# A change to a kernel

A Trainium2 kernel in raw Bass. Each change is traced through the code before it is run; then its result is given, and at the end why.

## The inputs

From the reference program:

~~~python
D_MODEL = 2048
BATCH = 1
SEQ = 256
DEPTH = 1
SSM_EXPAND = 2
D_INNER = SSM_EXPAND * D_MODEL
SSM_HEAD_DIM = 64
SSM_HEADS = D_INNER // SSM_HEAD_DIM
SSM_GROUPS = 8
SSM_STATE = 128
SSM_CONV = 4
SSM_CHUNK = 128
SSM_GN = SSM_GROUPS * SSM_STATE
SSM_CONV_DIM = D_INNER + 2 * SSM_GN
ATTN_HEADS = 32
ATTN_KV_HEADS = 4
ATTN_HEAD_DIM = 64
ATTN_GROUP = ATTN_HEADS // ATTN_KV_HEADS
ATTN_WIDTH = ATTN_HEADS * ATTN_HEAD_DIM
KV_WIDTH = ATTN_KV_HEADS * ATTN_HEAD_DIM
WINDOW = 128
N_BRANCH = 2
D_FF = 5632
FFN_CONV = 3
NORM_EPS = 1e-5
IN_SPLITS = (D_INNER, D_INNER + SSM_CONV_DIM, D_INNER + SSM_CONV_DIM + SSM_HEADS,
             D_INNER + SSM_CONV_DIM + SSM_HEADS + ATTN_WIDTH,
             D_INNER + SSM_CONV_DIM + SSM_HEADS + ATTN_WIDTH + KV_WIDTH,
             D_INNER + SSM_CONV_DIM + SSM_HEADS + ATTN_WIDTH + 2 * KV_WIDTH)
IN_PROJ_DIM = D_INNER + SSM_CONV_DIM + SSM_HEADS + ATTN_WIDTH + 2 * KV_WIDTH + N_BRANCH * D_MODEL
def setup_inputs(seed: int = 0) -> dict:
    key = jax.random.key(seed)
    ks = jax.random.split(key, 20)
    f32 = jnp.float32
    L = DEPTH
    def nrm(k, shape, scale):
        return jax.random.normal(k, shape, f32) * scale
    dt0 = jnp.exp(jax.random.uniform(ks[5], (L, SSM_HEADS), f32, np.log(1e-3), np.log(1e-1)))
    dt_bias = dt0 + jnp.log(-jnp.expm1(-dt0))
    return {
        'x': nrm(ks[0], (BATCH, SEQ, D_MODEL), 1.0),
        'attn_norm_w': 1.0 + nrm(ks[1], (L, D_MODEL), 0.02),
        'w_in': nrm(ks[2], (L, D_MODEL, IN_PROJ_DIM), D_MODEL ** -0.5),
        'ssm_conv_w': nrm(ks[3], (L, SSM_CONV, SSM_CONV_DIM), SSM_CONV ** -0.5),
        'ssm_conv_b': nrm(ks[4], (L, SSM_CONV_DIM), 0.02),
        'dt_bias': dt_bias,
        'a_log': jnp.log(jax.random.uniform(ks[6], (L, SSM_HEADS), f32, 1.0, 16.0)),
        'd_skip': 1.0 + nrm(ks[7], (L, SSM_HEADS), 0.02),
        'ssm_norm_w': 1.0 + nrm(ks[8], (L, D_INNER), 0.02),
        'attn_sinks': nrm(ks[9], (L, ATTN_HEADS), 0.5),
        'w_ssm_out': nrm(ks[10], (L, D_INNER, D_MODEL), D_INNER ** -0.5),
        'w_attn_out': nrm(ks[11], (L, ATTN_WIDTH, D_MODEL), ATTN_WIDTH ** -0.5),
        'w_o': nrm(ks[12], (L, D_MODEL, D_MODEL), D_MODEL ** -0.5),
        'ffn_norm_w': 1.0 + nrm(ks[13], (L, D_MODEL), 0.02),
        'w_ffn_in': nrm(ks[14], (L, D_MODEL, 2 * D_FF), D_MODEL ** -0.5),
        'ffn_conv_w': nrm(ks[15], (L, FFN_CONV, D_FF), FFN_CONV ** -0.5),
        'ffn_conv_b': nrm(ks[16], (L, D_FF), 0.02),
        'w_ffn_out': nrm(ks[17], (L, D_FF, D_MODEL), D_FF ** -0.5),
        'final_norm_w': 1.0 + nrm(ks[18], (D_MODEL,), 0.02),
    }
def setup_inputs(seed=0):
    import zlib
    import numpy as np
    out = dict(_drawn_inputs(seed))
    spreads = {}
    factors = {'attn_norm_w': 3.119,
     'ssm_conv_b': 3.874,
     'd_skip': 64.0,
     'ssm_norm_w': 5.382,
     'attn_sinks': 12.249,
     'ffn_norm_w': 3.886,
     'ffn_conv_b': 5.672,
     'final_norm_w': 8.07}
    for name, (base, spread) in spreads.items():
        noise = np.random.default_rng([zlib.crc32(name.encode()), seed]).standard_normal(out[name].shape)
        drawn = base * np.exp(spread * noise) if base else spread * noise
        out[name] = __import__('jax').numpy.asarray(drawn.astype(out[name].dtype))
    for name, factor in factors.items():
        out[name] = (out[name] * factor).astype(out[name].dtype)
    return out
~~~

## The kernel

This version passes the check below. Parts that the changes do not touch are left out, as marked.

~~~python
from contextlib import ExitStack
import concourse.bass as bass
from concourse import mybir
F32 = mybir.dt.float32
F32R = mybir.dt.float32r
ALU = mybir.AluOpType
ACT = mybir.ActivationFunctionType
AX = mybir.AxisListType
ds = bass.ds
P = 128
SEQ = 256
TT = SEQ // P
# ... lines 13 to 15 left out
SH, HD = 64, 64
G, NS = 8, 128
HG = SH // G
GW = DI // G
AH, KVH = 32, 4
# ... lines 21 to 69 left out
def build(nc, x, params, w_in, w_ssm, w_attn, w_o, w_fi, w_fo, fnorm, out):
# ... lines 71 to 74 left out
    with ExitStack() as ctx:
# ... lines 76 to 89 left out
        ident, top = place("ident", [P, P], top)
# ... lines 91 to 99 left out
        KB, NA, NSM = 1024, 48, DI // P
# ... lines 101 to 109 left out
        lg, a = place("lg", [P, 4, 2, 3 * P], region + 80 * KB)
        kcur, a = place("kcur", [P, SEQ], a)
        vcur, a = place("vcur", [P, TT, HD], a)
# ... lines 113 to 119 left out
        pT, a = place("pT", [P, 2, 2 * 3 * P], a)
# ... lines 121 to 141 left out
        triu = masks[:, 0, :]
        strict, a = place("strict", [P, P], a)
# ... lines 144 to 162 left out
        ps = ctx.enter_context(nc.psum_tensor("ps", [P, 8, 512], F32))
        A, B, M = 0, 2, 4
        def quarter_turned(i):
            if i == 3:
                return ps[:, M:M + 4, 0:SEQ]
            if i == 2:
                return acts[:, KD + 8:KD + 12, :]
            return ps[:, M + 2 * i:M + 2 * i + 2, :].rearrange("p b (c n) -> p (b c) n", c=2)
        def sem(name):
            return ctx.enter_context(nc.semaphore(name))
        raw_landed = [sem(f"raw_landed{i}") for i in range(SLOTS)]
        hi_ready, lo_ready, unit_used = sem("hi_ready"), sem("lo_ready"), sem("unit_used")
        pair_free = {A: sem("pair_a_free"), B: sem("pair_b_free")}
        x_landed = [sem(f"x_landed{j}") for j in range(4)]
        h1_landed = [sem(f"h1_landed{t}") for t in range(TT)]
        norm_landed, par_landed, fw_landed = sem("norm_landed"), sem("par_landed"), sem("fw_landed")
        ident_ready, consts_ready, squares_done = sem("ident_ready"), sem("consts_ready"), sem("squares_done")
        mean_ready, rstd_ready = sem("mean_ready"), sem("rstd_ready")
        panel_added, rb_ready, rt_turned = sem("panel_added"), sem("rb_ready"), sem("rt_turned")
        panel_turned = sem("panel_turned")
        norm_turned, uh_ready, u_ready = sem("norm_turned"), sem("uh_ready"), sem("u_ready")
        dt_abs, dt_exp, dt_done, dt_turned, dtt_ready = (sem("dt_abs"), sem("dt_exp"), sem("dt_done"),
                                                         sem("dt_turned"), sem("dtt_ready"))
        cum_done, acol_ready, cum_stored = sem("cum_done"), sem("acol_ready"), sem("cum_stored")
        k_turned, kdup_ready, k_cur, v_cur = sem("k_turned"), sem("kdup_ready"), sem("k_cur"), sem("v_cur")
        q_scaled = sem("q_scaled")
# ... lines 189 to 195 stand in the diff
        y_done, y_skipped, y_gated, y_squared = sem("y_done"), sem("y_skipped"), sem("y_gated"), sem("y_squared")
        y_summed, y_meaned, y_mean_ready, y_rstd = sem("y_summed"), sem("y_meaned"), sem("y_mean_ready"), sem("y_rstd")
        y_spread, y_rt, y_kept = sem("y_spread"), sem("y_rt"), sem("y_kept")
        ah_ready, al_ready = sem("ah_ready"), sem("al_ready")
        half_kept, cs_ready = sem("second_half_kept"), sem("cs_ready")
        sgs_ready, sga_ready = sem("sgs_ready"), sem("sga_ready")
        merged, m_turned, mh_ready, ml_ready = sem("merged"), sem("m_turned"), sem("mh_ready"), sem("ml_ready")
        gs_ready, fconv_first, fconv_done, gelu_ready = (
            sem("gs_ready"), sem("fconv_first"), sem("fconv_done"), sem("gelu_ready"))
        ht_ready, hh_ready, hl_ready = sem("ht_ready"), sem("hh_ready"), sem("hl_ready")
        tile0_done = sem("tile0_done")
        y_final, out_written = (sem("y_final_vector"), sem("y_final_scalar")), sem("out_written")
# ... lines 208 to 211 left out
        def _(sp):
# ... lines 213 to 252 left out
            def row_load(g):
                sp.dma_start(rows_b[:].rearrange("p h c n -> p (h c n)"),
                             cum_rows[g:g + 1, :].to_broadcast([P, HG * SEQ])).then_inc(rows_landed, 16)
# ... lines 256 to 286 left out
            sp.dma_start(fw[:], fnorm.to_broadcast([P, D])).then_inc(fw_landed, 16)
# ... lines 288 to 300 left out
        def _(po):
            po.memset(ident[:], 0.0)
            po.drain()
            po.affine_select(out=ident[:], in_=ident[:], compare_op=ALU.not_equal, fill=1.0,
                             base=0, pattern=[[-1, P]], channel_multiplier=1).then_inc(ident_ready, 1)
            po.memset(neghalf[:], -0.5)
            po.memset(inv_w[:], 1.0 / GW)
            po.memset(masks[:], 1.0)
            po.memset(strict[:], 1.0)
            for h in range(AH):
                po.memset(nslope[:, h:h + 1], -2.0 ** (-8.0 / AH * (h + 1)))
            po.iota(disti[:, 0:P], [[-1, P]], base=0, channel_multiplier=1)
            po.iota(disti[:, P:3 * P], [[-1, 2 * P]], base=P, channel_multiplier=1)
            po.drain()
            for i in (0, 2):
                po.affine_select(out=masks[:, i, :], in_=masks[:, i, :], compare_op=ALU.is_ge, fill=0.0,
                                 base=0, pattern=[[1, P]], channel_multiplier=-1)
            po.affine_select(out=strict[:], in_=strict[:], compare_op=ALU.is_ge, fill=0.0,
                             base=-1, pattern=[[-1, P]], channel_multiplier=1)
            po.tensor_copy(dist[:], disti[:])
            po.drain()
            po.affine_select(out=dist[:, 0:P], in_=dist[:, 0:P], compare_op=ALU.is_ge, fill=BIG,
                             base=0, pattern=[[-1, P]], channel_multiplier=1)
            po.affine_select(out=dist[:, P:3 * P], in_=dist[:, P:3 * P], compare_op=ALU.is_ge, fill=BIG,
                             base=P, pattern=[[-1, 2 * P]], channel_multiplier=1)
            po.drain()
            po.affine_select(out=dist[:, P:3 * P], in_=dist[:, P:3 * P], compare_op=ALU.is_ge, fill=BIG,
                             base=-1, pattern=[[1, 2 * P]], channel_multiplier=-1).then_inc(consts_ready, 1)
            def root(n, t0=0, t1=TT):
                po.wait_ge(mean_ready, n)
                po.tensor_tensor(rstd[:, t0:t1], ssum[:, t0:t1], neghalf[:, t0:t1], ALU.pow).then_inc(rstd_ready, 1)
            root(1)
            def y_root(k):
                po.wait_ge(y_mean_ready, k + 1)
                po.tensor_tensor(rstd[:], ssum[:], neghalf[:], ALU.pow).then_inc(y_rstd, 1)
            with po.Fori(0, G) as g:
                y_root(g)
            def k_static(h):
                po.tensor_copy(kcur[:], kdup[:, ds(h, 1), :].rearrange("p a n -> p (a n)")).then_inc(k_cur, 1)
            def v_static(h):
                po.tensor_copy(vcur[:], vtok[:, :, ds(h * HD, HD)]).then_inc(v_cur, 1)
            def q_scaled_in(j, pair, n):
# ... lines 343 to 360 stand in the diff
        @block.scalar
        def _(act):
            def hi_of(s, d):
                act.wait_ge(raw_landed[s % SLOTS], d * 4 + 16 * (s // SLOTS + 1))
                if s >= SLOTS:
                    act.wait_ge(unit_used, d + (s - SLOTS + 1))
                act.activation(hi[:, s % SLOTS, :], raw[:, s % SLOTS, :], ACT.Copy).then_inc(hi_ready, 1)
            def half_keep(pair, done):
                act.wait_ge(unit_used, done)
                act.activation(hb[:], ps[:, pair:pair + 2, SEQ:2 * SEQ], ACT.Copy).then_inc(half_kept, 1)
            def x_squares(t, j):
                for i in range(2):
                    act.wait_ge(x_landed[2 * j + i], 16 * TT)
                act.drain()
                return act.activation(xsq[:], x_tok[:, t, j * (D // 2):(j + 1) * (D // 2)], ACT.Square,
                                      accum_out=ss[:, t, j:j + 1])
            def tile_hi(name, base, k):
                act.wait_ge(norm_turned, base + k % (4 if base else KD) + 1)
                act.activation(uHL[:, k, 0, :], ps[:, M + k % 4, 0:SEQ], ACT.Identity,
# ... lines 380 to 399 left out
            act.activation(dt_hl[:, :, 0, :], raw[:, U_DT % SLOTS, :].rearrange("p (k n) -> p k n", n=SH),
                           ACT.Copy).then_inc(hi_ready, 1)
            def dt_keep():
                act.wait_ge(unit_used, U_DT + 1)
                act.activation(hb[0:SH, 0], ps[0:SH, M + 1, SEQ:2 * SEQ], ACT.Copy)
                act.activation(hb[0:SH, 1], ps[SH:P, M + 1, 0:SEQ], ACT.Copy).then_inc(half_kept, 1)
            def dt_exps():
                act.wait_ge(dt_abs, 1)
                act.wait_ge(par_landed, 16)
                act.activation(dtw[:, 1, :], dtw[:, 1, :], ACT.Exp, scale=-1.0)
                act.activation(dtw[:, 7, 0:1], par[0:SH, PC["a_log"]:PC["a_log"] + 1], ACT.Exp).then_inc(dt_exp, 1)
            def att_exps(h, i):
# ... lines 412 to 451 stand in the diff
                    act.activation(cv[:, slot, :], cs[:, i, :], ACT.Identity,
                                   scale=pcol("conv_w", ch * TAPS + (TAPS - 1)), bias=pcol("conv_b", ch)) \
                        .then_inc(conv_first, 1)
            def silu_conv(k):
                act.wait_ge(conv_done, k * 3 + 3)
                act.activation(sv[:].rearrange("p a n -> p (a n)"), cv[:].rearrange("p a n -> p (a n)"),
                               ACT.Silu).then_inc(sv_ready, 1)
# ... lines 459 to 461 left out
            def drops(k, c):
                if c == 0:
                    act.wait_ge(rows_landed, k * 16 + 16)
                for h in range(HG):
                    act.activation(dec[:, h, 2 * c, :], rows_b[:, h, c, :], ACT.Relu, scale=-1.0,
                                   bias=acol[:, c, ds(k * HG + h, 1)])
            def decays(k):
                act.drain()
                for c in (0, 2):
                    act.activation(dec[:, :, c, :], dec[:, :, c, :], ACT.Exp, scale=-1.0)
            def cross_decays(k):
                for h in range(HG):
                    last = act.activation(dec[:, h, 1, :], rows_b[:, h, 1, :], ACT.Exp,
                                          bias=acol[:, 2, ds(k * HG + h, 1)])
# ... lines 476 to 517 left out
            def keys_side(u):
# ... lines 519 to 532 left out
                if u == 5:
                    act.wait_ge(k_turned, 1)
                    act.activation(kdup[:].rearrange("p (a h) n -> p a (h n)", a=2), ps[:, M + 2:M + 4, :],
                                   ACT.Copy, scale=HD ** -0.5).then_inc(kdup_ready, 1)
                if u == 15:
                    act.wait_ge(cum_done, 1)
                    act.activation(acol[:].rearrange("p a n -> p (a n)"), ps[:, M + 1, 0:3 * SH], ACT.Copy)
                    act.activation(act_rows[:], ps[0:SH, M + 1, SEQ:2 * SEQ], ACT.Copy).then_inc(acol_ready, 1)
# ... lines 541 to 566 left out
            def q_block(h, body, older=True):
                for u in range(Q_UN):
                    hi_of(U_Q + u, h * Q_UN)
                    if u == 2 and older:
                        q_second(h)
                    if u == 6:
                        act.wait_ge(pair_free[A if older else B], h + J_Q)
                        half_keep(B, h * Q_UN + (U_Q + 4))
                    body(u)
            def first_head(u):
                if u == 3:
                    gate(sgs, A, U_X + X_UN, sgs_ready)
                if u == 7:
                    act.wait_ge(y_kept, G)
                att_side(0, u, older=False)
            q_block(0, first_head, older=False)
            def later_head(h, u):
                att_side(h, u)
                if u % 2 == 0:
                    c = ds(h * 16 + (2 * u - 16), 4)
                    act.activation(aHs[:, c, :], acts[:, c, :], ACT.Copy).then_inc(ah_ready, 1)
            with act.Fori(1, KVH - 1) as h:
# ... lines 589 to 594 left out
                    gate(sgs, A, d + U_M, sgs_ready)
            def attn_hi(i):
                act.activation(aHa[:, 4 * i:4 * i + 4, :], acts[:, NSM + 4 * i:NSM + 4 * i + 4, :],
                               ACT.Copy).then_inc(ah_ready, 1)
            for u in range(M_UN):
                hi_of(U_M + u, 0)
                if u == 2:
# ... lines 602 to 618 stand in the diff
                    hi_of(U_M + u, m * M_UN)
                    next_gate(m * M_UN, u)
                    merge_gates(m * M_UN, u)
            def merged_hi(i):
                act.wait_ge(m_turned, i + 1)
                act.activation(mH[:, 4 * i:4 * i + 4, :], quarter_turned(i), ACT.Copy).then_inc(mh_ready, 1)
            last = (M_IT - 1) * M_UN
            for u in range(M_UN - 8):
# ... lines 627 to 629 left out
                if u in (19, 21, 27):
                    merged_hi((19, 21, 27).index(u))
# ... lines 632 to 634 left out
            def square_panel(n, j):
                act.wait_ge(panel_added, n)
                for t in range(TT):
                    act.drain()
                    last = act.activation(sqo[:], h1[:, t, j * W5:(j + 1) * W5], ACT.Square, accum_out=ss[:, t, j:j + 1])
# ... lines 640 to 653 left out
            def gate_start(f):
                act.wait_ge(gs_ready, f + 1)
                for i in range(2):
                    act.activation(gv[:, i, :], gs[:, i, :], ACT.Identity,
                                   scale=pcol("ffn_conv_w", f * (2 * FTAPS) + (i * FTAPS + FTAPS - 1)),
                                   bias=pcol("ffn_conv_b", f * 2 + i)).then_inc(fconv_first, 1)
# ... lines 660 to 662 left out
            def h_hi(f):
                act.wait_ge(ht_ready, f + 1)
                act.activation(hH[:, ds(f * 2, 2), :], ht[:], ACT.Copy).then_inc(hh_ready, 1)
# ... lines 666 to 706 left out
            for t in range(TT):
                act.wait_ge(panel_added, 8 + t)
                act.drain()
                act.activation(sqo[:], h1[:, t, 3 * W5:D], ACT.Square, accum_out=ss[:, t, 3:4]).then_inc(squares_done, 1)
# ... lines 711 to 714 left out
        def _(ve):
# ... lines 716 to 719 left out
            def mean(n, t0=0, t1=TT):
                ve.tensor_reduce(ssum[:, t0:t1, None], ss[:, t0:t1, 0:n], op=ALU.add, axis=AX.X)
                ve.drain()
                ve.tensor_scalar(ssum[:, t0:t1], ssum[:, t0:t1], 1.0 / D, EPS, ALU.mult, ALU.add).then_inc(mean_ready, 1)
# ... lines 724 to 739 left out
            def spread(n):
                ve.wait_ge(rstd_ready, n)
                ve.tensor_copy(rb[:], rstd[:, :, None].to_broadcast([P, TT, P])).then_inc(rb_ready, 1)
            def take_rt(n):
                ve.wait_ge(rt_turned, n)
                ve.tensor_copy(rt[:], ps[:, M, 0:SEQ])
                ve.drain()
# ... lines 747 to 749 left out
            def scaled(dst, pair, n):
                halves(dst, pair, n)
                ve.drain()
# ... lines 753 to 757 left out
            ve.drain()
# ... lines 759 to 763 left out
            def dt_take():
# ... lines 765 to 767 left out
                ve.drain()
                ve.tensor_tensor(W(0), W(0), hb[0:SH, 1], ALU.add)
                ve.drain()
                ve.tensor_tensor(W(0), W(0), rt[0:SH, :], ALU.mult)
                ve.drain()
                ve.tensor_scalar(W(0), W(0), par[0:SH, PC["dt_bias"]:PC["dt_bias"] + 1], None, ALU.add)
                ve.drain()
# ... lines 775 to 777 left out
            def atanh_start():
                ve.wait_ge(dt_exp, 1)
                ve.tensor_scalar(W(3), W(1), 2.0, None, ALU.add)
                ve.drain()
                ve.reciprocal(W(4), W(3))
                ve.drain()
                ve.tensor_tensor(W(3), W(1), W(4), ALU.mult)
                ve.drain()
                ve.tensor_tensor(W(4), W(3), W(3), ALU.mult)
                ve.drain()
                ve.tensor_scalar(W(5), W(4), 1.0 / 17, None, ALU.mult)
                ve.drain()
            def atanh_terms(*ns):
                for n in ns:
                    ve.scalar_tensor_tensor(out=W(5), in0=W(5), scalar=1.0 / n, in1=W(4), op0=ALU.add, op1=ALU.mult)
                    ve.drain()
            def dt_end():
                ve.scalar_tensor_tensor(out=W(5), in0=W(5), scalar=1.0, in1=W(3), op0=ALU.add, op1=ALU.mult)
                ve.drain()
                ve.scalar_tensor_tensor(out=W(0), in0=W(5), scalar=2.0, in1=W(2), op0=ALU.mult, op1=ALU.add)
                ve.drain()
                ve.tensor_scalar(W(6), W(0), dtw[:, 7, 0:1], -1.0, ALU.mult, ALU.mult).then_inc(dt_done, 1)
            ve.wait_ge(consts_ready, 1)
            def dt_side(u):
# ... lines 802 to 812 left out
                if u == 13:
                    ve.wait_ge(dt_turned, 1)
                    ve.tensor_copy(dtt[:].rearrange("p a c n -> p (a c n)"), ps[:, M, 0:2 * TT * SH]).then_inc(dtt_ready, 1)
                if u == 17:
                    skips = par[:, PC["d_skip"]:PC["d_skip"] + SH].rearrange("p (i j) -> p i j", j=2)
                    for j in range(2):
                        r = slice(j * HD, (j + 1) * HD)
# ... lines 820 to 825 stand in the diff
                for j in range(2):
                    last = ve.scalar_tensor_tensor(out=lg[:, i, j, :], in0=dist[:],
                                                   scalar=nslope[:, ds(h * HK + (2 * i + j), 1)],
# ... lines 829 to 837 stand in the diff
                ve.drain()
                ve.tensor_scalar(S[:, 1, :], S[:, 4, :], -1.0, None, ALU.mult)
                ve.tensor_tensor(pairs(S[:, 2, :]), sink, pairs(S[:, 4, :]), ALU.subtract).then_inc(max_ready, 1)
            def att_probs(h, i):
                S = stat[:, i]
                ve.wait_ge(exps_done, h * 4 + (i + 1))
                ve.tensor_tensor(S[:, 4, :], S[:, 3, :], S[:, 2, :], ALU.add)
# ... lines 845 to 853 stand in the diff
                    att_probs(h - 1, 2 + u // 2)
                if u in (4, 6):
                    att_probs(h, u // 2 - 2)
            def att_side(h, u, older=True):
                if u == 0 and older:
                    att_logits(h - 1, 3)
                if u in (2, 4, 6):
# ... lines 861 to 863 left out
            def conv_rest(n0, tiles):
                ve.wait_ge(conv_first, n0 + 2)
                for tap in range(TAPS - 1):
                    sh = TAPS - 1 - tap
                    for i, (slot, ch) in enumerate(tiles):
                        last = ve.scalar_tensor_tensor(out=cv[:, slot, sh:SEQ], in0=cs[:, i, 0:SEQ - sh],
                                                       scalar=pcol("conv_w", ch * TAPS + tap), in1=cv[:, slot, sh:SEQ],
                                                       op0=ALU.mult, op1=ALU.add)
                        if tap == TAPS - 2 and i == 1:
                            last.then_inc(conv_done, 1)
                    ve.drain()
# ... lines 875 to 903 left out
            def ssd_blocks(k, half):
# ... lines 905 to 908 left out
                ve.tensor_tensor(d, d, m, ALU.mult).then_inc(g_ready, 1)
# ... lines 910 to 916 left out
            def ssd_gate(k):
                ve.wait_ge(sz_ready, k + 1)
                ve.tensor_tensor(y[:], y[:], szb[:], ALU.mult).then_inc(y_gated, 1)
# ... lines 920 to 923 left out
            def ssd_mean(k):
                ve.wait_ge(y_meaned, k + 1)
                ve.tensor_scalar(ssum[:], ps[:, M + 3, SEQ:SEQ + TT], EPS, None, ALU.add).then_inc(y_mean_ready, 1)
            def ssd_spread(k):
                ve.wait_ge(y_rstd, k + 1)
                ve.tensor_copy(rb[:], rstd[:, :, None].to_broadcast([P, TT, P])).then_inc(y_spread, 1)
# ... lines 930 to 937 left out
            def ssd_side(k, u, at=STEPS, older=True):
# ... lines 939 to 942 left out
                if u == at["inputs"]:
                    ve.drain()
                    ssd_inputs(k)
                    ve.drain()
# ... lines 947 to 950 left out
                if u == at["skip"]:
                    ssd_skip(k)
                    ve.drain()
# ... lines 954 to 987 left out
            for u in range(Q_UN):
                att_first(0, u, older=False)
# ... lines 990 to 993 left out
                att_side(0, u, older=False)
            with ve.Fori(1, KVH - 1) as h:
# ... lines 996 to 1004 left out
            def merge_ssm(m, d, u):
                if u == 18:
                    ve.wait_ge(unit_used, d + (U_M + 16))
                    ve.wait_ge(sgs_ready, m * TT + TT)
                    ve.tensor_tensor(mraw[:, :, ds(m * W5, W5)], ps[:, B:B + 2, :], sgs[:], ALU.mult) \
                        .then_inc(pair_free[B], 1)
            def merge_attn(m, done):
                ve.wait_ge(unit_used, done)
                ve.wait_ge(sga_ready, m * TT + TT)
                ve.tensor_tensor(sga[:], ps[:, B:B + 2, :], sga[:], ALU.mult).then_inc(pair_free[B], 1)
                ve.drain()
                ve.tensor_tensor(mraw[:, :, ds(m * W5, W5)], mraw[:, :, ds(m * W5, W5)], sga[:], ALU.add) \
                    .then_inc(merged, 1)
            for u in range(M_UN):
                if u < 8:
                    att_first(KVH - 1, u)
                elif u == 8:
                    att_probs(KVH - 1, 2)
                elif u == 10:
                    att_probs(KVH - 1, 3)
                lo_of(U_M + u, 0)
                if u < 8:
                    q_rest(KVH - 1, u)
                    att_side(KVH - 1, u)
# ... lines 1029 to 1036 stand in the diff
                    merge_attn(0, U_M + 32)
            def merged_turn(i, q, dst):
                if q == 0:
                    ve.drain()
                dst = dst.rearrange("p i (t n) -> p i t n", t=TT)
                src = mraw[q * B32:(q + 1) * B32, :, ds(i * W5, W5)].rearrange("p t (i n) -> p i t n", i=4)
                for j in range(P // B32):
# ... lines 1044 to 1060 left out
            for u in range(M_UN - 8):
                lo_of(U_M + u, last)
                merge_ssm(M_IT - 1, last, u)
                if u in (20, 22, 28):
                    merged_lo((20, 22, 28).index(u))
# ... lines 1066 to 1077 left out
            def panel_turn(j, q):
                dst = uT[:, 4 * j:4 * j + 4, 1, :].rearrange("p i (t n) -> p i t n", t=TT)
                src = h1[:, :, j * W5:(j + 1) * W5].rearrange("p t (i n) -> p i t n", i=4)
                if q == 0:
                    ve.drain()
# ... lines 1083 to 1117 left out
            def gate_rest(f):
                ve.wait_ge(fconv_first, f * 2 + 2)
                for tap in range(FTAPS - 1):
# ... lines 1121 to 1125 left out
                    if tap < FTAPS - 2:
                        ve.drain()
                last.then_inc(fconv_done, 1)
            def h_of(f):
                scaled(ht[:], B, f * 2 + (H_F + 2))
                ve.drain()
                ve.wait_ge(gelu_ready, f + 1)
                ve.tensor_tensor(ht[:], ht[:], gv[:], ALU.mult).then_inc(ht_ready, 1)
# ... lines 1134 to 1177 left out
            for t in range(TT):
# ... lines 1179 to 1183 left out
                ve.drain()
# ... lines 1185 to 1188 left out
                ve.tensor_scalar(yw[:, t, OUT_COLS[0]], yw[:, t, OUT_COLS[0]], rstd[:, t:t + 1], None,
                                 ALU.mult).then_inc(y_final[0], 1)
        @block.tensor
        def _(pe):
# ... lines 1193 to 1262 left out
            for k in range(KD):
                last = pe.matmul(ps[:, M + 1, :], dt_hl[:, k].rearrange("p a n -> p (a n)"),
# ... lines 1265 to 1267 left out
            def turn_dt():
                pe.wait_ge(dt_done, 1)
                for a, w in ((0, 0), (1, 6)):
                    for c in range(TT):
                        o = (a * TT + c) * SH
                        last = pe.transpose(ps[:, M, o:o + SH], dtw[:, w, c * P:(c + 1) * P], ident[0:SH, 0:SH])
                last.then_inc(dt_turned, 1)
            def turn_keys():
                pe.wait_ge(pair_free[B], 1)
                for h in range(KVH):
                    for t in range(TT):
                        o = (h % 2) * SEQ + t * P
                        src = ktok[:, t, h].rearrange("p a d -> p (a d)")
                        last = pe.transpose(ps[:, M + 2 + h // 2, o:o + P], src, ident[:])
                last.then_inc(k_turned, 1)
            def cumulate():
                pe.wait_ge(dtt_ready, 1)
                ad = [dtt[:, 1, c, :] for c in range(TT)]
                for i, (w, c) in enumerate(((triu, 0), (triu, 1), (strict[:], 0))):
                    pe.matmul(ps[:, M + 1, i * SH:(i + 1) * SH], w, ad[c], start=True, stop=True)
                for c in range(TT):
                    last = pe.matmul(ps[0:SH, M + 1, SEQ + c * P:SEQ + (c + 1) * P], ad[c], triu, start=True, stop=True)
                last.then_inc(cum_done, 1)
            def first_head(h):
                return isinstance(h, int) and h == 0
            def scores(h, i):
                if i % 2 == 0:
                    pe.wait_ge(q_scaled, h * 2 + (i // 2 + 1))
                if i == 0:
                    pe.wait_ge(k_cur, h + 1)
                if i or not first_head(h):
                    pe.wait_ge(logits_done, h * 4 + i)
                for blk, cols, keys in ((0, slice(0, P), slice(0, P)), (1, slice(P, 3 * P), slice(0, SEQ))):
                    for j in range(2):
                        r = slice(j * HD, j * HD + HD)
                        last = pe.matmul(ps[:, M + j, cols], qT[r, i, blk * P:(blk + 1) * P], kcur[r, keys],
                                         start=True, stop=True)
# ... lines 1305 to 1353 stand in the diff
                    pe.wait_ge(y_skipped, k)
                pe.matmul(ps[:, M, 0:2 * P], sv[:, 4, 0:P], sv[:, 5, :], start=True, stop=True)
                pe.matmul(ps[:, M, 2 * P:3 * P], sv[:, 4, P:SEQ], sv[:, 5, P:SEQ], start=True, stop=True)
                for c in range(TT):
                    for i in range(4):
                        last = pe.transpose(ps[:, M + 1 + c, i * P:(i + 1) * P], sv[:, i, c * P:(c + 1) * P], ident[:])
                last.then_inc(x_turned, 1)
            def y_of(k):
                for i in range(4):
                    if i % 2 == 0:
                        pe.wait_ge(g_ready, k * 2 + (1 + i // 2))
                    for j in range(2):
                        h, r = 2 * i + j, slice(j * HD, (j + 1) * HD)
                        out, c = ps[r, M + 1 + i // 2, (i % 2) * SEQ:(i % 2 + 1) * SEQ], slice(h * HD, (h + 1) * HD)
# ... lines 1368 to 1370 left out
            def mean_y(k):
                pe.wait_ge(y_summed, k + 1)
                for t in range(TT):
                    last = pe.matmul(ps[:, M + 3, SEQ + t:SEQ + t + 1], ysum[:, t * P:(t + 1) * P], inv_w[:, 0:1],
                                     start=True, stop=True)
                last.then_inc(y_meaned, 1)
            def turn_root(k):
                pe.wait_ge(y_spread, k + 1)
                for t in range(TT):
                    last = pe.transpose(ps[:, M + 3, t * P:(t + 1) * P], rb[:, t, :], ident[:])
                last.then_inc(y_rt, 1)
            def ssd_after(k, u, older=True, at=(2, 9, 16)):
                if u == 0 and older:
                    turn_root(k - 1)
                if u == at[0]:
                    turn_x(k, not older)
# ... lines 1387 to 1432 left out
            for u in range(Q_UN):
                att_before(0, u, older=False)
# ... lines 1435 to 1437 left out
            with pe.Fori(1, KVH - 1) as h:
# ... lines 1439 to 1442 left out
            def merge(d, m, u, first=False):
# ... lines 1444 to 1447 left out
                elif u == 16:
# ... lines 1449 to 1455 left out
                elif u < 24:
                    eighth(U_M + 16, d, u - 16, A)
                elif u < 32:
                    eighth(U_M + 24, d, u - 24, B, ATT)
                else:
                    eighth(U_M + 32, d, u - 32, A)
            for u in range(M_UN):
# ... lines 1463 to 1471 stand in the diff
                    pe.wait_ge(al_ready, u // 2 + 1)
                elif 24 <= u < 32:
                    pe.wait_ge(al_ready, (u - 24) // 2 + 9)
                merge(0, 0, u, first=True)
            with pe.Fori(1, M_IT - 1) as m:
                for u in range(M_UN):
                    merge(m * M_UN, m, u)
            def turn_merged(i):
                pe.wait_ge(merged, i + 1)
                pe.wait_ge(ml_ready, i)
                for k in range(4 * i, 4 * i + 4):
                    for t in range(TT):
                        last = pe.transpose(ps[:, M + k % 4, t * P:(t + 1) * P], mraw[:, t, k * P:(k + 1) * P], ident[:])
# ... lines 1485 to 1491 left out
            for j in range(4):
                if j == 0:
                    pe.wait_ge(sga_ready, TT * M_IT)
                elif j == 1:
# ... lines 1496 to 1566 left out
~~~

## The check

Each version is built for the chip and then run in the instruction-level simulator with its race detector on. The run must end, and the outputs must be finite and agree with the reference within bounds. A version can fail by a data race, a semaphore race, a deadlock, NaN or inf, wrong values, a read of memory that it has not written, or a refusal by the build. The simulator fills memory that was never written with NaN and refuses most reads of bytes that still belong to an earlier tile.

## Change 1, to the kernel above

~~~diff
--- before.py
+++ after.py
@@ -189,7 +189,7 @@
         scores_done, logits_done, max_ready = sem("scores_done"), sem("logits_done"), sem("max_ready")
         exps_done, probs_ready, probs_turned, pt_ready = (sem("exps_done"), sem("probs_ready"),
                                                           sem("probs_turned"), sem("pt_ready"))
-        pv_done, attn_out = sem("pv_done"), sem("attn_out")
+        pt_kept, pv_done, attn_out = sem("pt_kept"), sem("pv_done"), sem("attn_out")
         sv_ready, z_scaled, rows_landed, rows_used = sem("sv_ready"), sem("z_scaled"), sem("rows_landed"), sem("rows_used")
         conv_first, conv_done, sz_ready = sem("conv_first"), sem("conv_done"), sem("sz_ready")
         decay_ready, x_turned, g_ready = sem("decay_ready"), sem("x_turned"), sem("g_ready")
@@ -343,18 +343,31 @@
                 po.wait_ge(pair_free[pair], n)
                 q = qT[:, 2 * j:2 * j + 2, :]
                 po.tensor_tensor(q, q, rt[:, None, :].to_broadcast([P, 2, SEQ]), ALU.mult).then_inc(q_scaled, 1)
+            def att_masks(h, i):
+                po.wait_ge(pt_kept, h * 4 + (i + 1))
+                p = pT[:, i % 2].rearrange("p (j c n) -> p j c n", j=2, c=3)
+                po.tensor_tensor(p[:, :, 2, :], p[:, :, 1, :], triu[:, None, :].to_broadcast([P, 2, P]), ALU.mult)
+                po.tensor_tensor(p[:, :, 1, :], p[:, :, 1, :], strict[:, None, :].to_broadcast([P, 2, P]),
+                                 ALU.mult).then_inc(pt_ready, 1)
             po.wait_ge(kdup_ready, 1)
             k_static(0)
             v_static(0)
             q_scaled_in(0, A, J_X + 1)
             q_scaled_in(1, B, J_X + 1)
+            att_masks(0, 0)
             with po.Fori(1, KVH) as h:
                 q_scaled_in(0, B, h + J_Q)
+                att_masks(h - 1, 1)
                 po.wait_ge(scores_done, h * 4)
                 k_static(h)
+                att_masks(h - 1, 2)
                 q_scaled_in(1, A, h + J_Q)
+                att_masks(h - 1, 3)
                 po.wait_ge(pv_done, h * 4)
                 v_static(h)
+                att_masks(h, 0)
+            for i in range(1, 4):
+                att_masks(KVH - 1, i)
             root(2)
             root(3, 0, 1)
             root(4, 1, 2)
@@ -412,40 +425,31 @@
                 act.wait_ge(max_ready, h * 4 + (i + 1))
                 S = stat[:, i]
                 for j in range(2):
-                    act.activation(lg[:, i, j, 0:P], lg[:, i, j, 0:P], ACT.Exp, bias=S[:, 1, 2 * j:2 * j + 1],
-                                   accum_out=S[:, 3, 2 * j:2 * j + 1])
-                    act.activation(lg[:, i, j, P:3 * P], lg[:, i, j, P:3 * P], ACT.Exp, bias=S[:, 1, 2 * j + 1:2 * j + 2],
-                                   accum_out=S[:, 3, 2 * j + 1:2 * j + 2])
+                    for b in range(2):
+                        n = 2 * j + b
+                        act.activation(lg[:, i, j, b * P:(b + 1) * P], lg[:, i, j, b * P:(b + 1) * P], ACT.Exp,
+                                       bias=S[:, 1, n:n + 1], accum_out=S[:, 3, n:n + 1])
                 act.activation(S[:, 2, :], S[:, 2, :], ACT.Exp).then_inc(exps_done, 1)
             def att_turned(h, i):
                 act.wait_ge(probs_turned, h * 4 + (i + 1))
-                act.activation(pT[:, i % 2], ps[:, M + 2:M + 4, :].rearrange("p b n -> p (b n)")[:, 0:6 * P],
-                               ACT.Copy).then_inc(pt_ready, 1)
+                act.activation(pT[:, i % 2].rearrange("p (j n) -> p j n", j=2)[:, :, 0:2 * P],
+                               ps[:, M + 2, :].rearrange("p (j n) -> p j n", j=2), ACT.Copy).then_inc(pt_kept, 1)
             def att_keep(h, i):
                 act.wait_ge(pv_done, h * 4 + (i + 1))
                 act.activation(acts[:, ds(h * 4 + (NSM + i), 1), :].rearrange("p a n -> p (a n)"),
-                               ps[:, M + 3, SEQ:2 * SEQ], ACT.Copy).then_inc(attn_out, 1)
+                               ps[:, M + 3, (i % 2) * SEQ:(i % 2 + 1) * SEQ], ACT.Copy).then_inc(attn_out, 1)
             def att_side(h, u, older=True, newer=True):
+                if u in (0, 2, 4, 6) and older:
+                    att_keep(h - 1, u // 2)
+                if u in (1, 3) and older:
+                    att_turned(h - 1, 2 + u // 2)
                 if u == 1 and older:
-                    att_keep(h - 1, 1)
-                    att_turned(h - 1, 2)
                     att_exps(h - 1, 3)
-                if u == 3:
-                    if older:
-                        att_keep(h - 1, 2)
-                        att_turned(h - 1, 3)
-                    if newer:
-                        att_exps(h, 0)
-                if u == 5:
-                    if older:
-                        att_keep(h - 1, 3)
-                    if newer:
-                        att_turned(h, 0)
-                        att_exps(h, 1)
-                if u == 7 and newer:
-                    att_keep(h, 0)
-                    att_turned(h, 1)
-                    att_exps(h, 2)
+                if u == 3 and newer:
+                    att_exps(h, 0)
+                if u in (5, 7) and newer:
+                    att_turned(h, u // 2 - 2)
+                    att_exps(h, u // 2 - 1)
             def conv_start(n, tiles):
                 act.wait_ge(cs_ready, n)
                 for i, (slot, ch) in enumerate(tiles):
@@ -602,17 +606,14 @@
                     q_second(KVH - 1)
                 if u < 8:
                     att_side(KVH - 1, u)
-                elif u < 11:
+                elif u < 15:
                     att_side(KVH, u - 8, newer=False)
-                    if u > 8:
+                    if u in (9, 10):
                         attn_hi(u - 9)
-                elif u == 11:
-                    att_keep(KVH - 1, 2)
-                    att_turned(KVH - 1, 3)
-                    att_keep(KVH - 1, 3)
-                elif u < 14:
-                    act.drain()
-                    attn_hi(u - 10)
+                    if u == 12:
+                        attn_hi(2)
+                elif u == 15:
+                    attn_hi(3)
                 merge_gates(0, u)
             with act.Fori(1, M_IT - 1) as m:
                 for u in range(M_UN):
@@ -820,6 +821,8 @@
                         ve.tensor_copy(dch[r, :, None], skips[r, :, j:j + 1])
             def pairs(t):
                 return t.rearrange("p (j b) -> p j b", b=2)
+            def packed(i):
+                return lg[:, i, :, 0:2 * P].rearrange("p j (b n) -> p j b n", b=2)
             def att_logits(h, i):
                 S = stat[:, i]
                 ve.wait_ge(scores_done, h * 4 + (i + 1))
@@ -829,9 +832,10 @@
                                                    in1=ps[:, M + j, 0:3 * P], op0=ALU.mult, op1=ALU.add)
                 last.then_inc(logits_done, 1)
                 ve.drain()
+                ve.tensor_tensor(lg[:, i, :, P:2 * P], lg[:, i, :, P:2 * P], lg[:, i, :, 2 * P:3 * P], ALU.max)
+                ve.drain()
                 mx = pairs(S[:, 0, :])
-                ve.tensor_reduce(mx[:, :, 0:1], lg[:, i, :, 0:P], op=ALU.max, axis=AX.X)
-                ve.tensor_reduce(mx[:, :, 1:2], lg[:, i, :, P:3 * P], op=ALU.max, axis=AX.X)
+                ve.tensor_reduce(mx[:, :, :, None], packed(i), op=ALU.max, axis=AX.X)
                 ve.drain()
                 sink = par[:, ds(h * HK + (PC["sinks"] + 2 * i), 2)][:, :, None].to_broadcast([P, 2, 2])
                 ve.tensor_tensor(pairs(S[:, 4, :]), mx, sink, ALU.max)
@@ -845,9 +849,7 @@
                 ve.drain()
                 ve.reciprocal(S[:, 5, :], S[:, 4, :])
                 ve.drain()
-                r = pairs(S[:, 5, :])
-                ve.tensor_tensor(lg[:, i, :, 0:P], lg[:, i, :, 0:P], r[:, :, 0:1].to_broadcast([P, 2, P]), ALU.mult)
-                ve.tensor_tensor(lg[:, i, :, P:3 * P], lg[:, i, :, P:3 * P], r[:, :, 1:2].to_broadcast([P, 2, 2 * P]),
+                ve.tensor_tensor(packed(i), packed(i), pairs(S[:, 5, :])[:, :, :, None].to_broadcast([P, 2, 2, P]),
                                  ALU.mult).then_inc(probs_ready, 1)
             def att_first(h, u, older=True):
                 if u in (0, 2) and older:
@@ -1029,8 +1031,8 @@
                 elif u == 8:
                     att_logits(KVH - 1, 3)
                 merge_ssm(0, 0, u)
-                if 10 <= u < 14:
-                    i = u - 10
+                if u in (10, 11, 13, 16):
+                    i = (10, 11, 13, 16).index(u)
                     c = slice(NSM + 4 * i, NSM + 4 * i + 4)
                     branch_lo(9 + i, aL[:, c, :], acts[:, c, :], aHa[:, 4 * i:4 * i + 4, :])
                 if u == 34:
@@ -1305,49 +1307,38 @@
                 last.then_inc(scores_done, 1)
             def turn_probs(h, i):
                 pe.wait_ge(probs_ready, h * 4 + (i + 1))
-                if i or not first_head(h):
-                    pe.wait_ge(attn_out, h * 4 + i)
-                else:
+                if i == 0 and first_head(h):
                     pe.wait_ge(y_kept, G)
                 for j in range(2):
-                    for c in range(3):
-                        o = (3 * j + c) * P
-                        last = pe.transpose(ps[:, M + 2 + o // 512, o % 512:o % 512 + P],
-                                            lg[:, i, j, c * P:(c + 1) * P], ident[:])
+                    for c in range(2):
+                        o = (2 * j + c) * P
+                        last = pe.transpose(ps[:, M + 2, o:o + P], lg[:, i, j, c * P:(c + 1) * P], ident[:])
                 last.then_inc(probs_turned, 1)
             def values(h, i):
                 pe.wait_ge(pt_ready, h * 4 + (i + 1))
                 if i == 0:
                     pe.wait_ge(v_cur, h + 1)
+                if i > 1 or not first_head(h):
+                    pe.wait_ge(attn_out, h * 4 + (i - 1))
                 for j in range(2):
                     r = slice(j * HD, j * HD + HD)
                     p = pT[:, i % 2, j * 3 * P:(j + 1) * 3 * P]
-                    pe.matmul(ps[r, M + 3, SEQ:2 * SEQ], vcur[:, 0, :], p[:, 0:SEQ], start=True, stop=False)
-                    last = pe.matmul(ps[r, M + 3, SEQ + P:2 * SEQ], vcur[:, 1, :], p[:, SEQ:3 * P], start=False, stop=True)
+                    out = ps[r, M + 3, (i % 2) * SEQ:(i % 2 + 1) * SEQ]
+                    pe.matmul(out, vcur[:, 0, :], p[:, 0:SEQ], start=True, stop=False)
+                    last = pe.matmul(out[:, P:SEQ], vcur[:, 1, :], p[:, SEQ:3 * P], start=False, stop=True)
                 last.then_inc(pv_done, 1)
             def att_before(h, u, older=True):
-                if u == 0:
-                    if older:
-                        values(h - 1, 2)
-                    scores(h, 0)
+                if u % 2 == 0:
+                    scores(h, u // 2)
+                if u in (1, 3) and older:
+                    values(h - 1, 2 + u // 2)
                 if u == 1 and older:
                     turn_probs(h - 1, 3)
-                if u == 2:
-                    if older:
-                        values(h - 1, 3)
-                    scores(h, 1)
                 if u == 3:
                     turn_probs(h, 0)
-                if u == 4:
-                    values(h, 0)
-                    scores(h, 2)
-                if u == 5:
-                    turn_probs(h, 1)
-                if u == 6:
-                    values(h, 1)
-                    scores(h, 3)
-                if u == 7:
-                    turn_probs(h, 2)
+                if u in (5, 7):
+                    values(h, u // 2 - 2)
+                    turn_probs(h, u // 2 - 1)
             def turn_x(k, first=False):
                 pe.wait_ge(sv_ready, k + 1)
                 if not first:
@@ -1463,9 +1454,8 @@
                 if u < 16:
                     if u < 8:
                         att_before(KVH - 1, u)
-                    elif u == 8:
+                    elif u == 9:
                         values(KVH - 1, 2)
-                    elif u == 10:
                         turn_probs(KVH - 1, 3)
                     elif u == 11:
                         values(KVH - 1, 3)
~~~

### Trace

1. Hunks in order.
- Semaphores: adds `pt_kept`.
- Pool: adds `att_masks(h, i)`, which waits `pt_kept`, reads and writes `pT[:, i % 2]` with `triu` and `strict`, and increments `pt_ready`. It is placed among `k_static`, `v_static` and `q_scaled_in`.
- Scalar: exps cover columns 0:2P. `att_turned` copies bank M+2 only and increments `pt_kept`. `att_keep` reads half `i % 2` of bank M+3. `att_side` is re-timed.
- Scalar merge block: `att_side` runs to u=14, `attn_hi` runs at 9, 10, 12 and 15, and the `act.drain()` is gone.
- Vector: a max folds lg P:2P with 2P:3P; reduce and normalise use `packed(i)`. `branch_lo` moves to u=10, 11, 13, 16.
- Tensor: four transposes into M+2. `values` writes half `i % 2` of M+3 and takes over the `attn_out` wait, now for one less. `att_before` and the tail are re-timed.

2. Is the folding arithmetically right? For block 1, `dist[:, P:3P]` is P + p - n', valid where it is >= 0 and n' > p. At column m the previous half is valid for m > p and the current half for m <= p, so exactly one is valid and the max picks it. After the transpose, partition is key m and column is query n. `triu` keeps n - m >= 0, and `strict` keeps m - n - 1 >= 0. `att_masks` puts `triu` into c=2 (fed to `vcur[:, 1]`) and `strict` into c=1 (fed to `vcur[:, 0]`). The values are right.

3. Operands. Pool touches only SBUF (`pT`, masks). Vector's max has two SBUF inputs from the same tensor. `packed(i)` is [P,2,2,P]. Nothing illegal appears. Where `strict` and `masks` sit against other buffers is decided by lines left out.

4. Pool pair: the first op reads c=1 and writes c=2; the second rewrites c=1. This is write-after-read on the same partitions of one engine. Each Q7 core finishes its share of instruction N before it starts N+1, per the Trainium skill's GPSIMD page, so c=1 is read first. The increment sits on the second op, and each core has finished its share of the first by then.

5. `pT` reuse. PE order is turn(0)@3, values(0), turn(1)@5, values(1), turn(2)@7, values(2), turn(3)@1', values(3), turn(0')@3'. `att_turned(g+2)` waits `probs_turned`, which follows values(g) on PE, and matmuls complete in order. Slot g%2 is free. The removed `attn_out` wait for bank M+2 is replaced: turn(g+1) follows values(g), which waits `pt_ready` g+1, after `pt_kept` g+1. Bank M+2 is ordered.

6. Deadlock by hand, head h. values(h-1,2)@PE1 needs `attn_out` 4(h-1)+1, from keep(h-1,0)@ACT0. values(h-1,3)@3 needs keep(1)@2, values(h,0)@5 needs keep(2)@4, and values(h,1)@7 needs keep(3)@6. For h=1, i=0: `attn_out` >= 3. Pool masks(h-1,1) follows `q_scaled_in(0, B, h + J_Q)`; ACT's `half_keep(B, ...)` is at u=6 and waits a unit that PE issues before u=7. The exact Vector line is left out. Pool then needs `scores_done` 4h for `k_static`, reached at PE u=6. Last head: turn(3)@PE9 needs VE `att_probs(KVH - 1, 3)` at u=10, which needs exps(3)@ACT9; none of these printed lines waits for PE's unit 9. No cycle in the printed lines.

7. Bank M+3, which both halves share. With g = 4h+i, values(g) waits `attn_out` >= g-1, so only keep(0..g-2) has finished. Can keep(g-1) run with values(g)? keep(g-1) waits `pv_done` >= g, which is values(g-1). values(g) also waits `pt_ready` g+1, from turned(g). ACT's order is turned(h,0)@5, keep(h-1,3)@6, turned(h,1)@7, keep(h,0)@0', turned(h,2)@1', keep(h,1)@2'. So keep(g-1) comes after turned(g).

8. Take g=1 of head 0. ACT does turned(0,1)@7, exps(0,2), then u=0' with keep(0,0), reading `ps[:, M + 3, 0:SEQ]`. PE at u=7 does values(0,1), writing `ps[r, M + 3, SEQ:2*SEQ]` once Pool's masks finish; its `attn_out` wait is skipped for i=1 of the first head. For head 1, i=1, it waits `attn_out` 4, covering keeps 0..3, while keep(4) is the one in question. Nothing orders keep before values.

9. Does something order values(g) before keep(g-1) instead? exps(h,2) waits `max_ready`, from scores(2)@PE4, which is too early. `hi_of` at u=0' waits `unit_used` for a unit SLOTS back; the value of SLOTS is left out, but with two or more slots that unit is 6 or earlier, while values(h,1) stands at PE u=7. The two stay unordered. A middle trip, keep(1)@ACT2' against values(2)@PE1', looks alike; the last head's keep(0)@ACT8 against values(1)@PE7 as well.

10. The columns are disjoint, but the PSUM page of the Trainium skill says TensorE writing and ScalarE reading one bank × quadrant at once collide even on disjoint columns, with wrong data read. Before the change, `turn_probs` waited `attn_out` h*4+i before any write to M+3, and so kept the whole bank safe.

11. Scalar tail. keep(KVH-1,3) is at u=14 (`att_side(KVH, 6)`), writing `acts[NSM+15]`. At u=15 `hi_of` issues, then `attn_hi(3)` reads `acts[NSM+12:NSM+16]`. The old `act.drain()` before `attn_hi` is removed. Neither wait in `hi_of` follows from `attn_out` 16. Elsewhere this engine drains for read-after-write (`decays` after `drops`). Whether `merge_gates(0, 14)` drains is left out. This is a second probable unordered pair.

12. `branch_lo(12, ...)` at u=16 is given the count for `attn_hi(3)`@15, and PE needs the low parts only from u=24. This is in order.

13. Ranking: the M+3 conflict between `att_keep(h, 0)` and `values(h, 1)` comes first, in head 0, as an ordering missing on every schedule. The missing drain comes later. Arithmetic and progress look sound. The forecast is a race report; the remaining doubt is whether the detector judges PSUM by bank and whether hidden lines drain.

Verdict before the run: it fails with a data race (chance of passing: 22 in 100).

### Result

The version failed with a data race.

~~~text
PsumBankConflict: PSUM bank conflict (core 0): PE WRITE(ps) and the earlier Activation READ(ps) both use PSUM bank 7, partitions 0-31, and nothing orders them: the earlier instruction is Activation instruction #570 and engine PE is only synchronized with Activation instructions through #563.
Prior Instruction I-2979 : ACT Activation out=[dt.float32@acts_63_set:R[Activation_tmp_2977][[12288, 128], [1, 256]]] in=[dt.float32@ps_set+3584:[[4096, 128], [1, 256]], 0, 1, 0] func=ActivationFunctionType.Copy  update:S[attn_out]++1
Current Instruction I-9094 :  PE Matmult wait:S[pt_ready]>=2 out=[dt.float32@ps_set+3840:[[4096, 64], [1, 256]]] in=[dt.float32@pT_81_set+768:[[1536, 128], [1, 256]], dt.float32@vcur_74_set:[[128, 128], [1, 64]]] start_tensor_calc=True stop_tensor_calc=False tile_size=(128, 64) tile_position=(0, 0) 
~~~

## Trying a fix

Step 8 found it: I-2979 is `att_keep(0, 0)` (Activation #570), I-9094 the first matmul of `values(0, 1)`, in bank 7 = M + 3. The skipped `attn_out` wait must count the previous keep. Step 11's missing drain before `attn_hi(3)` is mended as well.

~~~diff
--- before.py
+++ after.py
@@ -614,4 +614,5 @@
                         attn_hi(2)
                 elif u == 15:
+                    act.drain()
                     attn_hi(3)
                 merge_gates(0, u)
@@ -1319,6 +1320,6 @@
                 if i == 0:
                     pe.wait_ge(v_cur, h + 1)
-                if i > 1 or not first_head(h):
-                    pe.wait_ge(attn_out, h * 4 + (i - 1))
+                if i or not first_head(h):
+                    pe.wait_ge(attn_out, h * 4 + i)
                 for j in range(2):
                     r = slice(j * HD, j * HD + HD)
~~~

Each `values` then starts after every earlier `att_keep`, so bank M + 3 has one user at a time. The new risk is deadlock: PE at u = 1, 3, 5, 7 waits for scalar work one unit later. That work needs only earlier PE units if `SLOTS` is 4, as `d * 4` suggests; the old kernel waited two units ahead. The drain covers the last keep. Left-out lines could still hide a second fault. Chance of passing: 82 in 100.

The patched version passed the check.

By the printed diff each `values` after the first now waits for the previous keep, and the pass shows that the conflict is gone and that no deadlock follows; the inference that `SLOTS` is 4 concerns a left-out line. The try's "must" is false: keeps moved ahead of the next `att_turned` would also be ordered, through `pt_ready`. The patch cures the race, giving up the overlap of a keep with the next `values`. The drain was not tested alone; the patched version was not run on a chip.

## Why change 1 failed

Two engines must not be in one bank × quadrant together, disjoint columns included; the message and the Trainium skill's PSUM page give this rule. Before the change, `turn_probs` waited `attn_out` at `h * 4 + i` ahead of `values` on the same queue. On a chip an overlap raises `PSUM_COLLISION` and can corrupt the read, so harm is possible (not run).

The trace in hindsight. The cause is the one forecast. Steps 7, 8 and 10 decided it, and they hold: the loosened count leaves out the previous keep, Scalar's order puts that keep behind the `att_turned` that `values` relies on, and separate columns do not help.

Step 13's doubt whether the detector judges PSUM by bank is settled: it does. Step 9 rested on `SLOTS` and step 6 partly on left-out Vector lines; the message bears step 9 out for this pair, and the pass of the patched version shows no deadlock there. Step 11's second suspect, the missing `act.drain()` between `att_keep(KVH-1, 3)` and `attn_hi(3)`, gets its drain in the patched version; whether the left-out lines of `merge_gates` drain already stays open, and no run shows what the check says without that drain.

To carry over. When two engines use separate columns of one PSUM bank and quadrant, as the two halves of a double buffer do, check that each access of the one is ordered before or after each access of the other, since the conflict goes by bank and quadrant, not by column. A wait loosened by one, as here, can take that order away.
